# A change to a kernel

A Trainium2 kernel in raw Bass. Each change is traced through the code before it is run; then its result is given, and at the end why.

## The inputs

From the reference program:

~~~python
D_MODEL = 1024
BATCH = 1
SEQ = 1024
DEPTH = 1
GRID_W = 64
CTX_LEN = 256
HEAD_DIM = 64
DIFF_HEADS = 4
DIFF_V_DIM = 2 * HEAD_DIM
GQA_HEADS = 8
GQA_KV_HEADS = 2
MIX_WIDTH = DIFF_HEADS * DIFF_V_DIM + GQA_HEADS * HEAD_DIM
IN_SIZES = (DIFF_HEADS * 2 * HEAD_DIM, DIFF_HEADS * 2 * HEAD_DIM, DIFF_HEADS * DIFF_V_DIM,
            GQA_HEADS * HEAD_DIM, GQA_KV_HEADS * HEAD_DIM, GQA_KV_HEADS * HEAD_DIM)
IN_WIDTH = sum(IN_SIZES)
ROPE_THETA = 10000.0
Q_BLOCK = 128
N_EXPERTS = 64
N_GROUPS = 8
TOPK_GROUPS = 4
TOP_K = 8
EXPERT_DIM = 256
SHARED_DIM = 256
ROUTED_SCALE = 2.5
EXPERT_BLOCK = 256
N_MOD = 6
EPS = 1e-6
kernel_name = "hybrid_diffattn_gqa_moe_dit_block"
_drawn_inputs = setup_inputs
def setup_inputs(seed: int = 0) -> dict:
    key = jax.random.key(seed)
    ks = jax.random.split(key, 32)
    f32 = jnp.float32
    def nrm(k, shape, scale):
        return jax.random.normal(k, shape, f32) * scale
    def gain(k, shape):
        return 1.0 + 0.1 * jax.random.normal(k, shape, f32)
    L, D = DEPTH, D_MODEL
    return {
        "x": nrm(ks[0], (BATCH, SEQ, D), 1.0),
        "c": nrm(ks[1], (BATCH, D), 1.0),
        "ctx": nrm(ks[2], (BATCH, CTX_LEN, D), 1.0),
        "c_ctx": nrm(ks[3], (D,), 1.0),
        "w_mod": nrm(ks[4], (L, D, N_MOD * D), D ** -0.5),
        "b_mod": nrm(ks[5], (L, N_MOD * D), 0.02),
        "g_pre_mix": gain(ks[6], (L, D)),
        "g_post_mix": gain(ks[7], (L, D)),
        "w_in": nrm(ks[8], (L, D, IN_WIDTH), D ** -0.5),
        "q_norm_g": gain(ks[9], (L, HEAD_DIM)),
        "k_norm_g": gain(ks[10], (L, HEAD_DIM)),
        "lambda_q1": nrm(ks[11], (L, HEAD_DIM), 0.1),
        "lambda_k1": nrm(ks[12], (L, HEAD_DIM), 0.1),
        "lambda_q2": nrm(ks[13], (L, HEAD_DIM), 0.1),
        "lambda_k2": nrm(ks[14], (L, HEAD_DIM), 0.1),
        "subln_g": gain(ks[15], (L, DIFF_V_DIM)),
        "w_out": nrm(ks[16], (L, MIX_WIDTH, D), MIX_WIDTH ** -0.5),
        "g_pre_ffn": gain(ks[17], (L, D)),
        "g_post_ffn": gain(ks[18], (L, D)),
        "w_router": nrm(ks[19], (L, D, N_EXPERTS), D ** -0.5),
        "router_bias": nrm(ks[20], (L, N_EXPERTS), 0.01),
        "w_exp_gate": nrm(ks[21], (L, N_EXPERTS, D, EXPERT_DIM), D ** -0.5),
        "w_exp_up": nrm(ks[22], (L, N_EXPERTS, D, EXPERT_DIM), D ** -0.5),
        "w_exp_down": nrm(ks[23], (L, N_EXPERTS, EXPERT_DIM, D), EXPERT_DIM ** -0.5),
        "w_sh_gate": nrm(ks[24], (L, D, SHARED_DIM), D ** -0.5),
        "w_sh_up": nrm(ks[25], (L, D, SHARED_DIM), D ** -0.5),
        "w_sh_down": nrm(ks[26], (L, SHARED_DIM, D), SHARED_DIM ** -0.5),
    }
def setup_inputs(seed=0):
    import zlib
    import numpy as np
    out = dict(_drawn_inputs(seed))
    spreads = {}
    factors = {}
    for name, (base, spread) in spreads.items():
        noise = np.random.default_rng([zlib.crc32(name.encode()), seed]).standard_normal(out[name].shape)
        drawn = base * np.exp(spread * noise) if base else spread * noise
        out[name] = __import__('jax').numpy.asarray(drawn.astype(out[name].dtype))
    for name, factor in factors.items():
        out[name] = (out[name] * factor).astype(out[name].dtype)
    return out
~~~

## The kernel

This version passes the check below. Parts that the changes do not touch are left out, as marked.

~~~python
import math
from contextlib import ExitStack
import numpy as np
import concourse.bass as bass
from concourse import mybir
F32 = mybir.dt.float32
F32R = mybir.dt.float32r
BF16 = mybir.dt.bfloat16
I32 = mybir.dt.int32
U32 = mybir.dt.uint32
ALU = mybir.AluOpType
ACT = mybir.ActivationFunctionType
AX = mybir.AxisListType
P = 128
D = 1024
KD = D // P
SEQ, CTX = 1024, 256
NT, NC = SEQ // P, CTX // P
KT_N = NT + NC
KEYS = SEQ + CTX
HD = 64
DH, GH, GKV = 4, 8, 2
NP = 8
NH = 2 * NP
QKW = 1664
NHEADS = QKW // HD
VW = 640
INW = 2304
E, FE = 64, 256
# ... lines 30 to 35 left out
DIFF_V = 2 * HD
NBLK = SEQ * TOPK // P + E
WS = 4
NPC = 6
SCALE = HD ** -0.5
# ... lines 41 to 47 left out
    def sem(self, st, name):
        return st.enter_context(self.nc.semaphore(name))
def chain(eng, s, start=0):
    n = [0]
    def step(ins):
        n[0] += 1
        ins.then_inc(s, 1)
        eng.wait_ge(s, start + n[0])
    step.n = n
    return step
A1, B1, A1C, B1C = range(4)
A2, B2, G1, G2 = range(4)
def modulation(b, a, ident, rows1, rows, nlam, mhalf, w_in, s_win):
    nc = b.nc
    SL, SW = 2, 512
    NS = 6 * D // SW
    with ExitStack() as ph:
# ... lines 65 to 72 left out
        lamv = b.sb(ph, "lambda_vecs", [P, 4, HD])
        lamj = b.sb(ph, "lambda_prod", [P, 2, HD])
# ... lines 75 to 79 left out
        s_exp = b.sem(ph, "m_exp")
# ... lines 81 to 87 left out
        s_dve = b.sem(ph, "m_dve")
        block = ph.enter_context(nc.Block())
        NSMALL = 2 + 1 + 4 + 4
        def half_row(n):
            r, h = divmod(n, 2)
# ... lines 93 to 110 left out
        def _(act):
# ... lines 112 to 114 left out
            for j, g in enumerate(("g_pre_mix", "g_post_mix", "g_pre_ffn", "g_post_ffn")):
                act.dma_start(grow[:, j], a[g].broadcast_to([2, D])).then_inc(s_small, 16)
            for j, v in enumerate(("lambda_q1", "lambda_k1", "lambda_q2", "lambda_k2")):
                act.dma_start(lamv[:, j], a[v].broadcast_to([P, HD])).then_inc(s_small, 16)
            act.wait_ge(s_c, 32)
            act.activation(sg[:], cs[:], ACT.Exp, scale=-1.0).then_inc(s_exp, 1)
            act.wait_ge(s_lam, 1)
            act.activation(lamt[:, 2:4], lamt[:, 0:2], ACT.Exp).then_inc(s_exp, 1)
            for n in range(1, 16, 2):
                act.wait_ge(s_bc, n + 1)
                act.activation(half_row(n), ps[:, n % 8], ACT.Copy).then_inc(s_out, 1)
        @block.vector
        def _(dve):
            step = chain(dve, s_dve)
            dve.wait_ge(s_c, 32)
            dve.wait_ge(s_exp, 1)
# ... lines 131 to 136 left out
            nc.vector.tensor_reduce(lamt[:, 0:2], lamj[:], AX.X, ALU.add).then_inc(s_lam, 1)
            dve.wait_ge(s_exp, 2)
            step(nc.vector.tensor_tensor(lamt[:, 4:5], lamt[:, 3:4], lamt[:, 2:3], ALU.subtract))
            step(nc.vector.tensor_scalar_add(nlam[:], lamt[:, 4:5], -LAM_INIT))
            mflat = mrow[:].rearrange("c s d -> c (s d)")
            with dve.Fori(0, NS // SL) as i:
                for u in range(SL):
                    dve.wait_ge(s_prod, i * SL + u + 1)
                    at = i * (SL * SW) + u * SW
                    nc.vector.tensor_tensor(mflat[:, ds(at, SW)], ps[0:2, u], brow[:, ds(at, SW)], ALU.add).then_inc(s_row, 1)
# ... lines 147 to 155 left out
        def _(pe):
# ... lines 157 to 169 left out
            for n in range(16):
                r, h = divmod(n, 2)
# ... lines 172 to 176 left out
def projections(b, a, ident, rows, mhalf, w_in, s_win, vv, qT_d, kT_d):
    nc = b.nc
    TURNS = KT_N // 2
    with ExitStack() as ph:
        kT = b.sb(ph, "kT", [P, 5, KEYS])
        xt = [b.sb(ph, f"x_tile{u}", [P, D]) for u in range(2)]
        hT = [b.sb(ph, f"hT{u}", [P, KD, P]) for u in range(2)]
        qk = b.sb(ph, "qk_rows", [P, QKW])
        t1 = b.sb(ph, "rope_a", [P, QKW])
        t2 = b.sb(ph, "rope_b", [P, QKW])
        rt = [b.sb(ph, f"rope_table{u}", [P, 2, HD]) for u in range(2)]
        junk = b.sb(ph, "square_out", [P, D], BF16)
        ssq = b.sb(ph, "sum_squares", [P, 2, 2])
        hss = b.sb(ph, "head_squares", [P, 32])
        gq = b.sb(ph, "q_gain", [P, HD])
        gk = b.sb(ph, "k_gain", [P, HD])
        qTs = b.sb(ph, "qT_stage", [P, NP, P])
        psT = b.pb(ph, "ps_transpose", [P, 3, 512])
        psC = b.pb(ph, "ps_chunk", [P, 5, 512])
        s_x = [b.sem(ph, f"x_loaded{u}") for u in range(2)]
        s_rt = [b.sem(ph, f"rope_loaded{u}") for u in range(2)]
        s_gain = b.sem(ph, "gain_loaded")
        s_sq = b.sem(ph, "sum_square")
        s_h = b.sem(ph, "h_ready")
        s_T = b.sem(ph, "group_transposed")
        s_Te = b.sem(ph, "group_out")
        s_ch = b.sem(ph, "chunk_done")
        s_che = b.sem(ph, "chunk_out")
        s_rh = b.sem(ph, "h_rstd")
        s_hv = b.sem(ph, "head_mean_square")
        s_rr = b.sem(ph, "head_rstd")
# ... lines 208 to 213 stand in the diff
              (2048, 256, [(0, 128, "qk", 1536), (128, 128, "v", 512)]),
              (0, 512, [(0, 512, "qk", 0)]), (1536, 512, [(0, 512, "gq", 512)])]
        HG, QG = (0, 6), (2, 8)
        NGR = 12
        def skipped(i, c):
            return isinstance(i, int) and i == 0 and c >= 3
        def first_qk(i, u):
            return TURNS * NGR + 4 * u if isinstance(i, int) and i == TURNS - 1 else (i + 1) * NGR + QG[u]
        QKG = [([1024 + j * P for j in range(4)], "k", 0), ([1536], "k", 4),
               ([j * P for j in range(4)], "q", 0), ([512 + j * P for j in range(4)], "q", 4)]
        xa, rope = a["tokens"], a["k_rope"]
        @block.sync
        def _(sp):
            sp.dma_start(gq[:], a["q_norm_g"].broadcast_to([P, HD])).then_inc(s_gain, 16)
            sp.dma_start(gk[:], a["k_norm_g"].broadcast_to([P, HD])).then_inc(s_gain, 16)
            for u in range(2):
                sp.dma_start(xt[u][:], xa[u * P:(u + 1) * P, :]).then_inc(s_x[u], 16)
                sp.dma_start(rt[u][:], rope[u * P:(u + 1) * P]).then_inc(s_rt[u], 16)
            def store(i, u):
                sp.wait_ge(s_Te, first_qk(i, u) + 4)
                for h in range(2):
                    sp.dma_start(qT_d[ds(i * 2 + u, 1), :, :, h].rearrange("o p j n -> (o p) j n"),
                                 qTs[h * HD:(h + 1) * HD]).then_inc(s_qd, 16)
            def turn(i, first=False):
                for u in range(2):
                    sp.wait_ge(s_T, i * NGR + (HG[u] + 2))
                    sp.dma_start(xt[u][:], xa[ds(i * (2 * P) + (2 + u) * P, P), :]).then_inc(s_x[u], 16)
                    if not first:
                        store(i - 1, u)
                for u in range(2):
                    sp.wait_ge(s_rope, i * 2 + (u + 1))
                    sp.dma_start(rt[u][:], rope[ds(i * (2 * P) + (2 + u) * P, P)]).then_inc(s_rt[u], 16)
# ... lines 246 to 257 stand in the diff
                act.wait_ge(s_x[u], i * 16 + 16)
                if not (isinstance(i, int) and i + u == 0):
                    act.wait_ge(s_sq, i * 2 + u)
                act.activation(junk[:], xt[u][:], ACT.Square, scale=D ** -0.5, accum_out=ssq[:, u, 0:1]).then_inc(s_sq, 1)
            def out_h(i, u):
                for g in range(2):
                    act.wait_ge(s_T, i * NGR + (HG[u] + g + 1))
                    act.activation(hT[u][:, 4 * g:4 * g + 4], psT[:, (HG[u] + g) % 3].rearrange("p (k n) -> p k n", k=4),
                                   ACT.Copy).then_inc(s_Te, 5 if isinstance(i, int) and i == 0 and g == 1 else 1)
            def out_chunk(i, u, c):
                if skipped(i, c):
                    return
                act.wait_ge(s_ch, i * 10 + (5 * u + c + 1))
                if c == 1 and u == 1:
                    act.wait_ge(s_rope, i * 2 + 1)
                if c == 1 and u == 0 and not (isinstance(i, int) and i == 0):
                    act.wait_ge(s_rope, i * 2)
                for o, w, kind, at in CH[c][2]:
                    src = psC[:, c, o:o + w]
                    if kind == "gq":
                        src = src.rearrange("p (a j d) -> p a j d", a=2, d=HD)
                        dst = qk[:, at:at + w].rearrange("p (j a d) -> p a j d", a=2, d=HD)
                    elif kind == "qk":
                        dst = qk[:, at:at + w]
                    else:
                        dst = vv[:, ds(i * 2 + u, 1), at:at + w].rearrange("p o n -> p (o n)")
                    ins = act.activation(dst, src, ACT.Copy)
                ins.then_inc(s_che, 3 if skipped(i, 3) and c == 2 else 1)
            def out_qk(i, u, first=False):
                for g, (cols, kind, at) in enumerate(QKG):
                    n = g + (4 * u if isinstance(i, int) and i == TURNS - 1 else QG[u])
                    act.wait_ge(s_T, first_qk(i, u) + (g + 1))
                    w = len(cols) * P
                    src = psT[:, n % 3, 0:w].rearrange("p (k n) -> p k n", n=P)
                    if kind == "k":
                        dst = kT[:, at:at + len(cols), ds(i * (2 * P) + u * P, P)]
                    else:
                        dst = qTs[:, at:at + 4]
                        if at == 0 and (u == 1 or not first):
                            act.wait_ge(s_qd, i * 64 + 32 * u)
                    act.activation(dst, src, ACT.Copy).then_inc(s_Te, 1)
            def turn(i, first=False, second=False, last=False):
                for u in range(2):
# ... lines 301 to 303 left out
                    if not first:
# ... lines 305 to 311 left out
            turn(0, first=True)
            turn(1, second=True)
            with act.Fori(2, TURNS - 1) as i:
                turn(i)
            turn(TURNS - 1, last=True)
            out_qk(TURNS - 1, 0)
            out_qk(TURNS - 1, 1)
        @block.gpsimd
        def _(pool):
# ... lines 321 to 338 left out
            with pool.Fori(0, TURNS - 1) as i:
                turn(i, False)
            turn(TURNS - 1, True)
        @block.vector
        def _(dve):
            HEAD, STEPS = 3, 2 * (1 + 6 + 1)
# ... lines 345 to 350 left out
            def rotary(step, u, i):
                dve.wait_ge(s_che, i * 10 + (5 * u + 5))
                ctx = isinstance(i, int) and i == 0
                if u == 1:
                    dve.wait_ge(s_T, first_qk(i, 0) + 4)
# ... lines 356 to 359 left out
                nh0 = (QKW - at0) // HD
                for at, nh, gain, hs in normed:
                    X = qk[:, at:at + nh * HD].rearrange("p (h d) -> p h d", d=HD)
                    J = t2[:, at:at + nh * HD].rearrange("p (h d) -> p h d", d=HD)
                    step(nc.vector.scalar_tensor_tensor(J, X, 1.0 / HD, X, ALU.mult, ALU.mult))
                    ins = nc.vector.tensor_reduce(hss[:, hs:hs + nh], J, AX.X, ALU.add)
                ins.then_inc(s_hv, 1)
                dve.wait_ge(s_rr, i * 2 + (u + 1))
                for at, nh, gain, hs in normed:
                    X = qk[:, at:at + nh * HD].rearrange("p (h d) -> p h d", d=HD)
                    r = hss[:, 16 + hs:16 + hs + nh]
                    step(nc.vector.tensor_tensor(X, X, r.unsqueeze(2).broadcast_to([P, nh, HD]), ALU.mult))
                    step(nc.vector.tensor_tensor(X, X, gain[:].unsqueeze(1).broadcast_to([P, nh, HD]), ALU.mult))
                dve.wait_ge(s_rt[u], i * 16 + 16)
                cosb = rt[u][:, 0:1, :].broadcast_to([P, nh0, HD])
                nc.vector.tensor_tensor(t1[:, at0:].rearrange("p (h d) -> p h d", d=HD),
                                        qk[:, at0:].rearrange("p (h d) -> p h d", d=HD), cosb, ALU.mult)
                for f in range(2):
# ... lines 378 to 380 left out
                    for s_ in range(2):
                        ins = nc.vector.tensor_tensor(T5[:, :, s_], X5[:, :, 1 - s_],
                                                      S5[:, s_:s_ + 1].broadcast_to([P, nh0, 16]), ALU.mult)
                step(ins)
                nc.vector.tensor_tensor(t1[:, at0:], t1[:, at0:], t2[:, at0:], ALU.add).then_inc(s_rope, 1)
            def turn(i, last, base):
                step = chain(dve, s_dve, base)
# ... lines 388 to 392 left out
                assert step.n[0] == (10 if isinstance(i, int) and i == 0 else 14 if last else STEPS), step.n[0]
            dve.wait_ge(s_gain, 32)
            step = chain(dve, s_dve)
# ... lines 396 to 400 left out
            with dve.Fori(1, TURNS - 1) as i:
                turn(i, False, i * STEPS + (HEAD - 6))
            turn(TURNS - 1, True, (TURNS - 1) * STEPS + (HEAD - 6))
        @block.tensor
        def _(pe):
            def bank_free(i, n):
                if isinstance(i, int) and i * NGR + n < 3:
                    return
                pe.wait_ge(s_Te, i * NGR + (n - 2))
# ... lines 410 to 417 left out
            def chunks(i, u):
                for c, (src, w, _) in enumerate(CH):
                    if skipped(i, c):
                        continue
                    if c == 0:
                        pe.wait_ge(s_Te, i * NGR + (HG[u] + 2))
                    if not (isinstance(i, int) and i == 0 and u == 0):
                        pe.wait_ge(s_che, i * 10 + (5 * (u - 1) + c + 1))
                    for k in range(KD):
                        last = nc.tensor.matmul(psC[:, c, 0:w], hT[u][:, k], w_in[:, k, src:src + w],
                                                start=(k == 0), stop=(k == KD - 1))
                    last.then_inc(s_ch, 3 if skipped(i, 3) and c == 2 else 1)
            def t_qk(i, u):
                pe.wait_ge(s_rope, i * 2 + (u + 1))
                for g, (cols, _, _) in enumerate(QKG):
                    n = g + (4 * u if isinstance(i, int) and i == TURNS - 1 else QG[u])
                    pe.wait_ge(s_Te, first_qk(i, u) + (g - 2))
                    for k, c in enumerate(cols):
                        last = nc.tensor.transpose(psT[:, n % 3, k * P:(k + 1) * P], t1[:, c:c + P], ident[:])
                    last.then_inc(s_T, 1)
            def turn(i, first=False):
                for u in range(2):
                    t_h(i, u)
                    if not first:
                        t_qk(i - 1, u)
                    chunks(i, u)
            pe.wait_ge(s_win, 16)
            turn(0, True)
            with pe.Fori(1, TURNS) as i:
                turn(i)
            t_qk(TURNS - 1, 0)
            t_qk(TURNS - 1, 1)
# ... lines 450 to 456 stand in the diff
        q2 = b.sb(ph, "q_high_low", [P, 2, NP * P], F32R)
        ks = b.sb(ph, "k_twice", [P, 3, KEYS])
        kh = b.sb(ph, "k_high", [P, NKH, KEYS], F32R)
        kl = b.sb(ph, "k_low", [P, NKH, KEYS], F32R)
        pr = b.sb(ph, "probs", [P, 2, KEYS])
        pT = b.sb(ph, "probsT", [P, 2, KT_N, P])
        mx = b.sb(ph, "chunk_max", [P, 4, 4])
        nb = b.sb(ph, "neg_max", [P, 4])
        sm = b.sb(ph, "chunk_sum", [P, 4, 4])
        rs = b.sb(ph, "row_scale", [P, 8])
        o1 = b.sb(ph, "o_first", [P, DIFF_V])
        o2 = b.sb(ph, "o_diff", [P, DIFF_V])
        oj = b.sb(ph, "o_square", [P, DIFF_V])
        ob = b.sb(ph, "o_tile", [P, D])
        sg = b.sb(ph, "sub_gain", [P, DIFF_V])
        psS = b.pb(ph, "ps_scores", [P, 3, 512])
        psP = b.pb(ph, "ps_probsT", [P, 3, 512])
        psO = b.pb(ph, "ps_out", [P, 2, 512])
# ... lines 475 to 481 stand in the diff
        s_kpl = b.sem(ph, "k_low_by_pool")
        s_g = b.sem(ph, "sub_gain_loaded")
        s_qk = b.sem(ph, "scores_chunk")
        s_nb = b.sem(ph, "neg_max_ready")
        s_exp = b.sem(ph, "probs_chunk")
        s_tp = b.sem(ph, "probsT_chunk")
        s_pta = b.sem(ph, "probsT_by_act")
        s_ptd = b.sem(ph, "probsT_by_dve")
        s_pv = b.sem(ph, "pv_done")
        s_of = b.sem(ph, "o_bank_read")
        s_ov = b.sem(ph, "o_mean_square")
        s_or = b.sem(ph, "o_rstd")
        s_ob = b.sem(ph, "o_part")
        s_od = b.sem(ph, "o_stored")
        s_obfree = b.sem(ph, "o_tile_free")
        s_carry = b.sem(ph, "a_carry")
        s_dve = b.sem(ph, "a_dve")
# ... lines 499 to 504 stand in the diff
        def q_low(dve, t, h):
            dve.wait_ge(s_qh[h], t + 1)
            nc.vector.tensor_tensor(q2[HD:P, h], qd[HD:P, h], q2[HD:P, h].bitcast(F32), ALU.subtract).then_inc(s_ql[h], 1)
        @block.sync
        def _(sp):
            sp.dma_start(sg[:], a["subln_g"].broadcast_to([P, DIFF_V])).then_inc(s_g, 16)
            def load_q(tile, h):
# ... lines 512 to 532 stand in the diff
                    load_q(i + (NC + 1), h)
            sp.wait_ge(s_ql[0], NT)
            load_q(NC, 0)
        @block.gpsimd
# ... lines 537 to 546 stand in the diff
                    nc.gpsimd.tensor_tensor(rs[:, 5:6], rs[:, 3:4], mhalf[:, 0:1], ALU.pow).then_inc(s_or, 1)
                pool.wait_ge(s_ob, i * DH + DH)
                pool.wait_ge(s_of, i * NH + (NH + 2))
                pool.sem_inc(s_carry, 1)
                pool.dma_start(o_d[ds(i * P, P), :], ob[:]).then_inc(s_od, 16)
                pool.wait_ge(s_od, i * 16 + 16)
                pool.sem_inc(s_obfree, 1)
        @block.scalar
# ... lines 555 to 579 stand in the diff
                        act.wait_ge(s_qk, i * C3 + C3 // 2)
                        q_high(act, i + 1, 0)
        @block.vector
        def _(dve):
            dve.sem_inc(s_of, 2)
            dve.wait_ge(s_g, 16)
            first = chain(dve, s_dve)
# ... lines 587 to 607 stand in the diff
                    r = rs[:, 0:1]
                    step(nc.vector.reduce_sum(r, sm[:, k % 4, 0:3], AX.X))
                    step(nc.vector.reciprocal(rs[:, 1:2], r))
                    r = rs[:, 1:2]
                    if p < DH and h == 0:
                        nc.vector.tensor_scalar_mul(o1[:], psO[:, k % 2, 0:DIFF_V], r).then_inc(s_of, 1)
                    elif p < DH:
                        step(nc.vector.tensor_tensor(rs[:, 2:3], r, nlam[:], ALU.mult))
                        dve.wait_ge(s_of, i * NH + (k + 2))
                        nc.vector.scalar_tensor_tensor(o2[:], psO[:, k % 2, 0:DIFF_V], rs[:, 2:3], o1[:], ALU.mult, ALU.add).then_inc(s_of, 1)
                        dve.wait_ge(s_of, i * NH + (k + 3))
                        nc.vector.tensor_tensor_reduce(out=oj[:], in0=o2[:], in1=o2[:], scale=1.0 / DIFF_V, scalar=EPS,
                                                       op0=ALU.mult, op1=ALU.add, accum_out=rs[:, 3:4]).then_inc(s_ov, 1)
                        dve.wait_ge(s_or, i * DH + (p + 1))
                        nc.vector.scalar_tensor_tensor(ob[:, p * DIFF_V:(p + 1) * DIFF_V], o2[:], rs[:, 5:6], sg[:],
                                                       ALU.mult, ALU.mult).then_inc(s_ob, 1)
                    else:
# ... lines 625 to 688 stand in the diff
    with ExitStack() as ph:
        w_o = b.sb(ph, "w_out_sb", [P, KD, D])
        w_r = b.sb(ph, "w_router_sb", [P, KD, E])
        w_g = b.sb(ph, "w_shared_gu", [P, KD, 2 * FE])
        w_d = b.sb(ph, "w_shared_down", [P, 2, D])
        bias = b.sb(ph, "router_bias_row", [P, E])
        ot = [b.sb(ph, f"o_in{u}", [P, D]) for u in range(2)]
        xr = [b.sb(ph, f"x_in{u}", [P, D]) for u in range(2)]
        oT = [b.sb(ph, f"oT{u}", [P, KD, P]) for u in range(2)]
        hT = [b.sb(ph, f"h2T{u}", [P, KD, P]) for u in range(2)]
        h2 = [b.sb(ph, f"h2_row{u}", [P, D]) for u in range(2)]
        tmp = b.sb(ph, "row_tmp", [P, D])
        rwb = b.sb(ph, "weight_piece", [P, 3, E], BF16)
        yb = [b.sb(ph, f"y_shared{u}", [P, D]) for u in range(2)]
        aT = b.sb(ph, "act_T", [P, 2, P])
        ga = [b.sb(ph, f"gate_a{u}", [P, FE]) for u in range(2)]
        gb = b.sb(ph, "gate_b", [P, FE])
        junk = b.sb(ph, "square_junk", [P, D], BF16)
        ms = b.sb(ph, "mean_squares", [P, 2, 8])
        sc = b.sb(ph, "scores", [P, 2, E])
        rw = b.sb(ph, "router_work", [P, 6, E])
        g8 = b.sb(ph, "group_top", [P, NG, 8])
        r8 = b.sb(ph, "router_small", [P, 6, 8])
        psT = b.pb(ph, "ps_t", [P, 2, 512])
        psY = b.pb(ph, "ps_y", [P, 4, 512])
        psR = b.pb(ph, "ps_r", [P, 512])
        psG = b.pb(ph, "ps_g", [P, 512])
        S = {n: b.sem(ph, "r_" + n) for n in (
            "weights", "T", "Te", "proj", "sqP", "rs1", "x1", "sqX", "rs2", "h2", "logit", "expR", "gu", "expG",
            "act", "down", "yout", "routed", "h2_stored", "y_stored", "dve", "pool", "hold", "carry")}
        s_o = [b.sem(ph, f"o_loaded{u}") for u in range(2)]
# ... lines 720 to 725 left out
        def _(sp):
# ... lines 727 to 729 left out
            with sp.Fori(0, TURNS - 1) as i:
# ... lines 731 to 736 left out
        def _(pool):
            with pool.Fori(0, TURNS) as i:
# ... lines 739 to 761 left out
        def _(act):
# ... lines 763 to 767 left out
            act.dma_start(bias[:], a["router_bias"].broadcast_to([P, E])).then_inc(S["weights"], 16)
# ... lines 769 to 771 left out
            with act.Fori(0, TURNS) as i:
                def out_T(dst, n, w=4):
                    act.wait_ge(S["T"], i * GR + (n + 1))
                    act.activation(dst, psT[:, n % 2, 0:w * P].rearrange("p (k n) -> p k n", n=P), ACT.Copy).then_inc(S["Te"], 1)
                def squares(u):
                    for h in range(2):
                        act.wait_ge(S["proj"], i * 4 + (2 * u + h + 1))
                        act.activation(junk[:, h * 512:(h + 1) * 512], psY[:, 2 * u + h], ACT.Square, scale=D ** -0.5,
                                       accum_out=ms[:, u, h:h + 1]).then_inc(S["sqP"], 1)
                    act.wait_ge(S["sqP"], i * 4 + (2 * u + 2))
                    act.wait_ge(S["x1"], i * 2 + (u + 1))
                    act.activation(junk[:], x1[:, ds(i * 2 + u, 1)].rearrange("p o n -> p (o n)"), ACT.Square,
                                   scale=D ** -0.5, accum_out=ms[:, u, 5:6]).then_inc(S["sqX"], 1)
                    act.wait_ge(S["sqX"], i * 2 + (u + 1))
                def exps(u):
                    act.wait_ge(S["logit"], i * 2 + (u + 1))
                    act.activation(sc[:, u], psR[:, 0:E], ACT.Exp, scale=-1.0).then_inc(S["expR"], 1)
                    act.wait_ge(S["gu"], i * 2 + (u + 1))
                    act.activation(ga[u][:], psG[:, 0:FE], ACT.Exp, scale=-1.0).then_inc(S["expG"], 1)
                def y_out(u):
                    for h in range(2):
                        act.wait_ge(S["down"], i * 4 + (2 * u + h + 1))
                        ins = act.activation(yb[u][:, h * 512:(h + 1) * 512], psY[:, 2 * u + h], ACT.Copy)
                    ins.then_inc(S["yout"], 1)
# ... lines 796 to 802 left out
                exps(0)
                for g in range(2):
                    out_T(hT[1][:, 4 * g:4 * g + 4], GHT[1] + g)
                exps(1)
# ... lines 807 to 812 left out
        def _(dve):
            STEPS = 2 * (2 + 3 + 23)
# ... lines 815 to 817 left out
            with dve.Fori(0, TURNS) as i:
                step = chain(dve, S["dve"], i * STEPS)
                def residual(u):
                    X = x1[:, ds(i * 2 + u, 1)].rearrange("p o n -> p (o n)")
# ... lines 822 to 825 left out
                    nc.vector.tensor_tensor(X, tmp[:], xr[u][:], ALU.add).then_inc(S["x1"], 1)
                    dve.wait_ge(S["rs2"], i * 2 + (u + 1))
                    dve.wait_ge(S["x1"], i * 2 + (u + 1))
                    step(nc.vector.scalar_tensor_tensor(tmp[:], X, ms[:, u, 7:8], rows[:, A2], ALU.mult, ALU.mult))
# ... lines 830 to 839 left out
                def route(u):
                    def steph(ins):
                        step(ins)
# ... lines 843 to 847 left out
                    steph(nc.vector.tensor_tensor(sel, s, bias[:], ALU.add))
                    for g in range(NG):
                        ins = nc.vector.max(g8[:, g], sel[:, g * 8:(g + 1) * 8])
                    step(ins)
# ... lines 852 to 867 left out
                    step(nc.vector.tensor_tensor_reduce(out=W, in0=s, in1=rw[:, 3], scale=1.0, scalar=0.0, op0=ALU.mult,
                                                        op1=ALU.add, accum_out=r8[:, 1, 0:1]))
                    step(nc.vector.reciprocal(r8[:, 1, 1:2], r8[:, 1, 0:1]))
                    step(nc.vector.tensor_scalar(W, W, r8[:, 1, 1:2], ROUTED_SCALE, ALU.mult, ALU.mult))
                    EN = entry[:, ds(i * 2 + u, 1)].rearrange("p o e c -> p (o e) c")
                    for c in range(3):
                        step(nc.vector.tensor_copy(rwb[:, c], W))
                        ins = nc.vector.tensor_copy(EN[:, :, 2 + c], rwb[:, c])
                        if c < 2:
                            step(nc.vector.tensor_tensor(W, W, rwb[:, c], ALU.subtract))
                    ins.then_inc(S["routed"], 1)
# ... lines 879 to 884 left out
                assert step.n[0] == STEPS, step.n[0]
        @block.tensor
        def _(pe):
            pe.wait_ge(S["weights"], NW * 16)
            with pe.Fori(0, TURNS) as i:
# ... lines 890 to 932 left out
def routing_tables(b, a, ident, entry, mask, rank, tab):
    nc = b.nc
    with ExitStack() as ph:
        before = b.sb(ph, "before", [P, P])
        part = b.sb(ph, "partition", [P, 1])
# ... lines 938 to 952 left out
        s_dve = b.sem(ph, "t_dve")
        block = ph.enter_context(nc.Block())
        @block.sync
        def _(sp):
            sp.dma_start(before[:], a["k_before"]).then_inc(s_ld, 16)
            sp.dma_start(part[:], a["k_part"]).then_inc(s_ld, 16)
        @block.gpsimd
        def _(pool):
# ... lines 961 to 964 left out
            nc.gpsimd.tensor_copy(entry[:, :, :, 1].rearrange("p t e -> p (t e)"), part[:].broadcast_to([P, NT * E]))
        @block.vector
        def _(dve):
            step = chain(dve, s_dve)
# ... lines 969 to 987 left out
            step(nc.vector.tensor_tensor(pcl, part[:], lastb, ALU.min))
# ... lines 989 to 991 left out
            step(nc.vector.reduce_sum(cl[:, 0:1], cmp, AX.X))
            step(nc.vector.reduce_sum(st, t0, AX.X))
            step(nc.vector.reduce_sum(cl[:, 2:3], t1, AX.X))
            step(nc.vector.tensor_tensor(cl[:, 1:2], part[:], st, ALU.subtract))
            step(nc.vector.tensor_scalar_min(cl[:, 1:2], cl[:, 1:2], 8.0))
            step(nc.vector.tensor_scalar(t2, od, part[:], None, ALU.is_le))
            step(nc.vector.reduce_sum(cl[:, 3:4], t2, AX.X))
            step(nc.vector.tensor_scalar_add(p3, part[:], -(WS - 1.0)))
            step(nc.vector.tensor_scalar(t3, od, p3, None, ALU.is_le))
            step(nc.vector.tensor_tensor(t3, t3, nbk, ALU.mult))
            step(nc.vector.reduce_sum(cl[:, 4:5], t3, AX.X))
# ... lines 1003 to 1029 left out
def experts(b, a, ident, entry, rank, tab, h2_d, y_d):
    nc = b.nc
    RING = 8
    with ExitStack() as ph:
# ... lines 1034 to 1036 left out
        part = b.sb(ph, "partition_p", [P, 2])
# ... lines 1038 to 1057 left out
        S = {n: b.sem(ph, "e_" + n) for n in (
            "const", "oh", "pieces", "piecesout", "tok", "xT", "hT", "gu", "exp", "act", "aTp",
            "aT", "dn", "y0", "y1", "target", "scat", "scatok", "landed", "dve", "carry", "zeroed")}
# ... lines 1061 to 1063 left out
        def read(eng, c, at, hi):
            return eng.value_load(tab[0:1, c, ds(at, 1)], min_val=0, max_val=hi)
# ... lines 1066 to 1072 left out
        def _(sp):
            sp.dma_start(count[:], a["k_count"]).then_inc(S["const"], 16)
            sp.dma_start(part[:, 0:1], a["k_part"]).then_inc(S["const"], 16)
# ... lines 1076 to 1082 left out
            with sp.Fori(0, E // WS) as i:
                for u in range(WS):
                    n = i * WS + (u + 1)
                    with sp.If(n < loaded):
                        done = read(sp, 4, n, NBLK)
                        sp.wait_ge(S["dn"], done * 2 + 1)
# ... lines 1089 to 1096 left out
        def _(pool):
            def gather(n, u, first=False):
                pool.wait_ge(S["tok"], n + 1)
                if not first:
# ... lines 1101 to 1125 left out
        def _(act):
            def out_x(n):
                for g in range(2):
                    act.wait_ge(S["xT"], n * 2 + (g + 1))
                    act.activation(hT[:, 4 * g:4 * g + 4], psX[:, g].rearrange("p (k n) -> p k n", n=P), ACT.Copy).then_inc(S["hT"], 1)
            def out_exp(n):
                act.wait_ge(S["gu"], n + 1)
                act.activation(ga[:], psG[:, 0:FE], ACT.Exp, scale=-1.0).then_inc(S["exp"], 1)
            def out_a(n):
                act.wait_ge(S["aTp"], n + 1)
                act.activation(aT[:], psA[:, 0:2 * P].rearrange("p (k n) -> p k n", n=P), ACT.Copy).then_inc(S["aT"], 1)
            def body(i, n, u):
# ... lines 1138 to 1141 left out
                act.activation(yb[u][:, 0:512], psY[:, 0], ACT.Copy, scale=wn[:, u:u + 1]).then_inc(S["y0"], 1)
# ... lines 1143 to 1150 left out
        def _(dve):
            HEAD, STEPS = 1 + 4 * 6 + 3, 3 + 6 + 1
            dve.wait_ge(S["const"], 32)
            dve.sem_inc(S["y1"], 1)
            first = chain(dve, S["dve"])
            first(nc.vector.tensor_scalar_add(part[:, 1:2], part[:, 0:1], float(SEQ)))
# ... lines 1157 to 1163 left out
            def indices(n, turn, u, step, head=False):
# ... lines 1165 to 1167 left out
                at = n & (RING - 1)
                W, T = wr[:, ds(at, 1)], sr[:, ds(at, 1)]
                step(nc.vector.scalar_tensor_tensor(tk[:, 0:1], pc[:, 0:1], float(P), pc[:, 1:2], ALU.mult, ALU.add))
                step(nc.vector.tensor_scalar(tk[:, 1:2], pc[:, NPC - 1:NPC], -1.0, 1.0, ALU.mult, ALU.add))
                step(nc.vector.tensor_tensor(tk[:, 1:2], tk[:, 1:2], part[:, 1:2], ALU.mult))
# ... lines 1173 to 1184 left out
            def body(i, n, u):
                step = chain(dve, S["dve"], n * STEPS + HEAD)
# ... lines 1187 to 1194 left out
                assert step.n[0] == STEPS
            one_hot(0, True)
            indices(0, 0, 0, first, True)
            one_hot(1)
            indices(1, 0, 1, first, True)
            one_hot(2)
            indices(2, 1, 0, first)
            one_hot(3)
            gate(0, first)
            indices(3, 1, 1, first)
            one_hot(4)
            assert first.n[0] == HEAD
# ... lines 1207 to 1264 left out
def final(b, a, rows, mhalf, x1, y_d, out):
    nc = b.nc
    with ExitStack() as ph:
# ... lines 1268 to 1275 left out
        s_dve = b.sem(ph, "f_dve")
# ... lines 1277 to 1287 left out
        def _(act):
            for t in range(NT):
# ... lines 1290 to 1292 left out
                act.activation(junk[:, t % 2], yt[:, t], ACT.Square, scale=D ** -0.5, accum_out=ms[:, 0, t:t + 1]).then_inc(s_sq, 1)
# ... lines 1294 to 1301 left out
        def _(dve):
            step = chain(dve, s_dve)
# ... lines 1304 to 1309 left out
def program(nc, a, out):
    b = Build(nc)
    qT_d = nc.dram_tensor("qT_scratch", [KT_N, HD, NP, 2, P], F32).ap()
    kT_d = nc.dram_tensor("kT_scratch", [5, P, KEYS], F32).ap()
# ... lines 1314 to 1316 left out
    with ExitStack() as top:
# ... lines 1318 to 1322 left out
        with ExitStack() as kv:
            with ExitStack() as ph:
# ... lines 1325 to 1327 left out
                vv = b.sb(kv, "values", [P, KT_N, VW])
                projections(b, a, ident, rows1, mhalf, w_in, s_win, vv, qT_d, kT_d)
            attention(b, a, ident, nlam, mhalf, vv, qT_d, kT_d, o_d)
# ... lines 1331 to 1339 left out
def rope_table():
    n = HD // 4
# ... lines 1342 to 1344 left out
    t = np.zeros((KEYS, 2, HD), np.float32)
# ... lines 1346 to 1373 left out
~~~

## The check

Each version is built for the chip and then run in the instruction-level simulator with its race detector on. The run must end, and the outputs must be finite and agree with the reference within bounds. A version can fail by a data race, a semaphore race, a deadlock, NaN or inf, wrong values, a read of memory that it has not written, or a refusal by the build. The simulator fills memory that was never written with NaN and refuses most reads of bytes that still belong to an earlier tile.

## Change 1, to the kernel above

~~~diff
--- before.py
+++ after.py
@@ -208,6 +208,7 @@
         s_pool = b.sem(ph, "p_pool")
         s_rope = b.sem(ph, "rope_done")
         s_qd = b.sem(ph, "qT_stored")
+        s_kd = b.sem(ph, "kT_stored")
         s_dve = b.sem(ph, "p_dve")
         block = ph.enter_context(nc.Block())
         CH = [(1024, 512, [(0, 512, "v", 0)]), (512, 512, [(0, 512, "qk", 1024)]),
@@ -246,12 +247,14 @@
             turn(0, True)
             with sp.Fori(1, TURNS - 1) as i:
                 turn(i)
+            done = (TURNS - 1) * 2 * P
             for t in (TURNS - 2, TURNS - 1):
                 for u in range(2):
                     store(t, u)
-            sp.wait_ge(s_Te, first_qk(TURNS - 1, 1) + 4)
-            sp.dma_start(kT_d.rearrange("j p n -> p j n"), kT[:]).then_inc(s_qd, 16)
-            sp.wait_ge(s_qd, KT_N * 32 + 16)
+                cols = slice(0, done) if t == TURNS - 2 else slice(done, KEYS)
+                sp.dma_start(kT_d[:, :, cols].rearrange("j p n -> p j n"), kT[:, :, cols]).then_inc(s_kd, 16)
+            sp.wait_ge(s_qd, KT_N * 32)
+            sp.wait_ge(s_kd, 32)
         @block.scalar
         def _(act):
             def square(i, u):
@@ -450,7 +453,7 @@
 def attention(b, a, ident, nlam, mhalf, vv, qT_d, kT_d, o_d):
     nc = b.nc
     NKH = 10
-    NAD = 6
+    NAD = 4
     CW = [(0, 512), (512, 512), (1024, 256)]
     with ExitStack() as ph:
         qd = b.sb(ph, "q_twice", [P, 2, NP * P])
@@ -475,7 +478,8 @@
         s_q = [b.sem(ph, f"qT_loaded{h}") for h in range(2)]
         s_qh = [b.sem(ph, f"q_high_ready{h}") for h in range(2)]
         s_ql = [b.sem(ph, f"q_low_ready{h}") for h in range(2)]
-        s_ks = [b.sem(ph, f"k_loaded{h}") for h in range(3)]
+        s_ka = [b.sem(ph, f"k_loaded{h}") for h in range(NAD)]
+        s_ks = [b.sem(ph, f"k_slot_loaded{h}") for h in range(3)]
         s_kh = b.sem(ph, "k_high_ready")
         s_kl = b.sem(ph, "k_low_ready")
         s_kph = b.sem(ph, "k_high_by_pool")
@@ -499,6 +503,8 @@
         block = ph.enter_context(nc.Block())
         C3 = 3 * NH
         HALF = NP // 2
+        def first_k(hd):
+            return (pr if hd < 2 else pT[:].rearrange("p a t n -> p a (t n)"))[:, hd % 2]
         def q_high(act, t, h):
             act.wait_ge(s_q[h], t * 32 + 32)
             act.activation(q2[:, h], qd[:, h], ACT.Copy).then_inc(s_qh[h], 1)
@@ -512,21 +518,20 @@
                 for r in range(2):
                     sp.dma_start(qd[r * HD:(r + 1) * HD, h].rearrange("p (j a n) -> p j a n", j=HALF, a=2),
                                  qT_d[ds(tile, 1), :, h * HALF:(h + 1) * HALF].rearrange("o p j a n -> (o p) j a n")).then_inc(s_q[h], 16)
-            def load_k(hd, slot):
+            def load_k(hd):
                 p, h = divmod(hd, 2)
                 for r in range(2):
-                    sp.dma_start(ks[r * HD:(r + 1) * HD, slot], kT_d[p, h * HD:(h + 1) * HD, :]).then_inc(s_ks[slot], 16)
-            load_k(0, 0)
+                    rr = slice(r * HD, (r + 1) * HD)
+                    dst, s_ = (first_k(hd)[rr], s_ka[hd]) if hd < NAD else (ks[rr, hd % 3], s_ks[hd % 3])
+                    sp.dma_start(dst, kT_d[p, h * HD:(h + 1) * HD, :]).then_inc(s_, 16)
+            load_k(0)
             load_q(NC, 0)
-            load_k(1, 1)
-            load_k(NAD, 2)
-            for hd in range(2, NAD):
-                sp.wait_ge(s_kl, hd - 1)
-                load_k(hd, hd % 2)
+            for hd in range(1, NAD + 3):
+                load_k(hd)
             load_q(NC, 1)
-            for hd in range(NAD + 1, NKH):
-                sp.wait_ge(s_kpl, hd - NAD)
-                load_k(hd, 2)
+            for hd in range(NAD + 3, NKH):
+                sp.wait_ge(s_kpl, hd - NAD - 2)
+                load_k(hd)
             with sp.Fori(0, NT - 1) as i:
                 for h in range(2):
                     sp.wait_ge(s_ql[h], i + 1)
@@ -537,10 +542,10 @@
         def _(pool):
             pool.sem_inc(s_obfree, 1)
             for hd in range(NAD, NKH):
-                pool.wait_ge(s_ks[2], (hd - NAD) * 32 + 32)
-                nc.gpsimd.tensor_copy(kh[:, hd], ks[:, 2]).then_inc(s_kph, 1)
+                pool.wait_ge(s_ks[hd % 3], (hd - NAD) // 3 * 32 + 32)
+                nc.gpsimd.tensor_copy(kh[:, hd], ks[:, hd % 3]).then_inc(s_kph, 1)
                 pool.wait_ge(s_kph, hd - NAD + 1)
-                nc.gpsimd.tensor_tensor(kl[:, hd], ks[:, 2], kh[:, hd].bitcast(F32), ALU.subtract).then_inc(s_kpl, 1)
+                nc.gpsimd.tensor_tensor(kl[:, hd], ks[:, hd % 3], kh[:, hd].bitcast(F32), ALU.subtract).then_inc(s_kpl, 1)
             with pool.Fori(0, NT) as i:
                 for p in range(DH):
                     pool.wait_ge(s_ov, i * DH + (p + 1))
@@ -555,25 +560,24 @@
         def _(act):
             act.sem_inc(s_exp, 3)
             for hd in range(NAD):
-                act.wait_ge(s_ks[hd % 2], (hd // 2) * 32 + 32)
-                act.activation(kh[:, hd], ks[:, hd % 2], ACT.Copy).then_inc(s_kh, 1)
+                act.wait_ge(s_ka[hd], 32)
+                act.activation(kh[:, hd], first_k(hd), ACT.Copy).then_inc(s_kh, 1)
                 if hd == 0:
                     q_high(act, 0, 0)
+            def exps(i, k):
+                act.wait_ge(s_nb, i * NH + (k + 1))
+                for j, (o, w) in enumerate(CW):
+                    act.activation(pr[:, k % 2, o:o + w], psS[:, j, 0:w], ACT.Exp, bias=nb[:, k % 4:k % 4 + 1],
+                                   scale=SCALE, accum_out=sm[:, k % 4, j:j + 1]).then_inc(s_exp, 1)
+            exps(0, 0)
             with act.Fori(0, NT) as i:
-                def exps(k):
-                    act.wait_ge(s_nb, i * NH + (k + 1))
-                    for j, (o, w) in enumerate(CW):
-                        act.activation(pr[:, k % 2, o:o + w], psS[:, j, 0:w], ACT.Exp, bias=nb[:, k % 4:k % 4 + 1],
-                                       scale=SCALE, accum_out=sm[:, k % 4, j:j + 1]).then_inc(s_exp, 1)
-                exps(0)
                 for k in range(NH):
                     for j in (0, 2):
                         o, w = CW[j]
                         act.wait_ge(s_tp, i * C3 + (3 * k + j + 1))
                         act.activation(pT[:, k % 2, o // P:(o + w) // P], psP[:, j, 0:w].rearrange("p (t n) -> p t n", n=P),
                                        ACT.Copy).then_inc(s_pta, 1)
-                    if k + 1 < NH:
-                        exps(k + 1)
+                    exps(i, k + 1)
                     if k == 2:
                         q_high(act, i, 1)
                     if k == 10:
@@ -587,21 +591,22 @@
             first(nc.vector.tensor_scalar_mul(sg[:], sg[:], 1.0 - LAM_INIT))
             for hd in range(NAD):
                 dve.wait_ge(s_kh, hd + 1)
-                nc.vector.tensor_tensor(kl[:, hd], ks[:, hd % 2], kh[:, hd].bitcast(F32), ALU.subtract).then_inc(s_kl, 1)
+                nc.vector.tensor_tensor(kl[:, hd], first_k(hd), kh[:, hd].bitcast(F32), ALU.subtract).then_inc(s_kl, 1)
                 if hd == 0:
                     q_low(dve, 0, 0)
             STEPS = NH * 3 + DH * (2 + 3) + GH * 2
+            def maxes(step, i, k):
+                for j, (o, w) in enumerate(CW):
+                    dve.wait_ge(s_qk, i * C3 + (3 * k + j + 1))
+                    ins = nc.vector.reduce_max(mx[:, k % 4, j:j + 1], psS[:, j, 0:w], AX.X)
+                    if j == 1:
+                        step(ins)
+                step(ins)
+                step(nc.vector.reduce_max(mx[:, k % 4, 3:4], mx[:, k % 4, 0:3], AX.X))
+                nc.vector.tensor_scalar_mul(nb[:, k % 4:k % 4 + 1], mx[:, k % 4, 3:4], -SCALE).then_inc(s_nb, 1)
+            maxes(first, 0, 0)
             with dve.Fori(0, NT) as i:
-                step = chain(dve, s_dve, i * STEPS + 1)
-                def maxes(k):
-                    for j, (o, w) in enumerate(CW):
-                        dve.wait_ge(s_qk, i * C3 + (3 * k + j + 1))
-                        ins = nc.vector.reduce_max(mx[:, k % 4, j:j + 1], psS[:, j, 0:w], AX.X)
-                        if j == 1:
-                            step(ins)
-                    step(ins)
-                    step(nc.vector.reduce_max(mx[:, k % 4, 3:4], mx[:, k % 4, 0:3], AX.X))
-                    nc.vector.tensor_scalar_mul(nb[:, k % 4:k % 4 + 1], mx[:, k % 4, 3:4], -SCALE).then_inc(s_nb, 1)
+                step = chain(dve, s_dve, i * STEPS + 4)
                 def finish(k):
                     p, h = divmod(k, 2)
                     dve.wait_ge(s_pv, i * NH + (k + 1))
@@ -625,64 +630,66 @@
                         j = p - DH
                         at = 512 + (j + 4 * h) * HD
                         nc.vector.tensor_scalar_mul(ob[:, at:at + HD], psO[:, k % 2, 0:HD], r).then_inc(s_of, 1)
-                maxes(0)
                 for k in range(NH):
-                    if k + 1 < NH:
-                        maxes(k + 1)
+                    maxes(step, i, k + 1)
                     o, w = CW[1]
                     dve.wait_ge(s_tp, i * C3 + (3 * k + 2))
                     nc.vector.tensor_copy(pT[:, k % 2, o // P:(o + w) // P], psP[:, 1, 0:w].rearrange("p (t n) -> p t n", n=P)).then_inc(s_ptd, 1)
-                    if k == 1:
+                    if k == 2:
                         dve.wait_ge(s_obfree, i + 1)
-                    if k >= 1:
-                        finish(k - 1)
+                    if k >= 2:
+                        finish(k - 2)
                     if k == 3:
                         q_low(dve, i, 1)
                     if k == 11:
                         q_low(dve, i + 1, 0)
+                finish(NH - 2)
                 finish(NH - 1)
                 assert step.n[0] == STEPS, step.n[0]
         @block.tensor
         def _(pe):
+            def qk_(i, k):
+                p, h = divmod(k % NH, 2)
+                hd = min(p, 4) * 2 + h
+                if k % 8 == 0:
+                    pe.wait_ge(s_ql[(k // 8) % 2], i + (k // NH + 1))
+                if hd < NAD:
+                    pe.wait_ge(s_kl, hd + 1)
+                else:
+                    pe.wait_ge(s_kpl, hd - NAD + 1)
+                at = (k % 8) * P
+                for j, (o, w) in enumerate(CW):
+                    pe.wait_ge(s_exp, i * C3 + (3 * k + j + 1))
+                    for part in (kh, kl):
+                        last = nc.tensor.matmul(psS[:, j, 0:w], q2[:, (k // 8) % 2, at:at + P], part[:, hd, o:o + w],
+                                                start=(part is kh), stop=(part is kl))
+                    last.then_inc(s_qk, 1)
+            def pv(i, k):
+                p, h = divmod(k, 2)
+                c, w = (p * DIFF_V, DIFF_V) if p < DH else (512 + h * HD, HD)
+                for t in range(KT_N):
+                    if t == 0:
+                        pe.wait_ge(s_of, i * NH + (k + 1))
+                        pe.wait_ge(s_pta, i * (2 * NH) + (2 * k + 1))
+                    if t == 4:
+                        pe.wait_ge(s_ptd, i * NH + (k + 1))
+                    if t == 8:
+                        pe.wait_ge(s_pta, i * (2 * NH) + (2 * k + 2))
+                    last = nc.tensor.matmul(psO[:, k % 2, 0:w], pT[:, k % 2, t], vv[:, t, c:c + w],
+                                            start=(t == 0), stop=(t == KT_N - 1))
+                last.then_inc(s_pv, 1)
+            qk_(0, 0)
             with pe.Fori(0, NT) as i:
-                def qk_(k):
-                    p, h = divmod(k, 2)
-                    hd = min(p, 4) * 2 + h
-                    if k % 8 == 0:
-                        pe.wait_ge(s_ql[k // 8], i + 1)
-                    if hd < NAD:
-                        pe.wait_ge(s_kl, hd + 1)
-                    else:
-                        pe.wait_ge(s_kpl, hd - NAD + 1)
-                    at = (k % 8) * P
-                    for j, (o, w) in enumerate(CW):
-                        pe.wait_ge(s_exp, i * C3 + (3 * k + j + 1))
-                        for part in (kh, kl):
-                            last = nc.tensor.matmul(psS[:, j, 0:w], q2[:, k // 8, at:at + P], part[:, hd, o:o + w],
-                                                    start=(part is kh), stop=(part is kl))
-                        last.then_inc(s_qk, 1)
-                qk_(0)
                 for k in range(NH):
-                    if k + 1 < NH:
-                        qk_(k + 1)
+                    qk_(i, k + 1)
                     for j, (o, w) in enumerate(CW):
                         pe.wait_ge(s_exp, i * C3 + (3 * k + j + 4))
                         for t in range(w // P):
                             last = nc.tensor.transpose(psP[:, j, t * P:(t + 1) * P], pr[:, k % 2, o + t * P:o + (t + 1) * P], ident[:])
                         last.then_inc(s_tp, 1)
-                    p, h = divmod(k, 2)
-                    c, w = (p * DIFF_V, DIFF_V) if p < DH else (512 + h * HD, HD)
-                    for t in range(KT_N):
-                        if t == 0:
-                            pe.wait_ge(s_of, i * NH + (k + 1))
-                            pe.wait_ge(s_pta, i * (2 * NH) + (2 * k + 1))
-                        if t == 4:
-                            pe.wait_ge(s_ptd, i * NH + (k + 1))
-                        if t == 8:
-                            pe.wait_ge(s_pta, i * (2 * NH) + (2 * k + 2))
-                        last = nc.tensor.matmul(psO[:, k % 2, 0:w], pT[:, k % 2, t], vv[:, t, c:c + w],
-                                                start=(t == 0), stop=(t == KT_N - 1))
-                    last.then_inc(s_pv, 1)
+                    if k >= 1:
+                        pv(i, k - 1)
+                pv(i, NH - 1)
 def output_and_router(b, a, ident, rows, mhalf, x1, entry, mask, o_d, h2_d, y_d):
     nc = b.nc
     TURNS = NT // 2
~~~

### Trace

1. The hunks, in order.
 - Projections: new semaphore `s_kd`. The single `kT` store becomes two, on column ranges 0:1024 and 1024:1280. The end waits become `s_qd` at 320 and `s_kd` at 32.
 - Attention: `NAD` goes from 6 to 4. There are four semaphores `s_ka`, and `s_ks` stays at three. `first_k` stages heads 0 and 1 in `pr` and heads 2 and 3 in `pT`.
 - sync: `load_k(hd)` chooses its own slot, and the waits on `s_kpl` are shifted.
 - gpsimd: `ks[:, hd % 3]` with waits on `s_ks[hd % 3]`.
 - scalar: `exps(0, 0)` is hoisted, and `exps(i, k + 1)` runs for every k.
 - vector: `maxes` is hoisted and rotated, the chain base becomes `i * STEPS + 4`, and `finish` lags by two.
 - tensor: `qk_` is rotated, and `pv` is moved one trip later, after the transposes of the next head.

2. The `kT` store. With `TURNS` = 5, `done` is 1024. `store(3, 1)` waits for `s_Te` at `first_qk(3, 1) + 4` = 48 + 8 + 4 = 60. ACT's turn 4 emits 2 + 4 + 2 + 4 = 12 groups on top of 48, so 60 covers `out_qk(3, 1)`, which writes columns 896 to 1023. For t = 4 the wait is 60 + 4 + 4 = 68, the last group. Increments: `s_qd` gets 10 * 32 = 320, and `s_kd` gets 2 * 16 = 32. The two column ranges are disjoint from what ACT is still writing. This closes.

3. Slots of `ks`. Heads 4 to 9 use slots 1, 2, 0, 1, 2, 0. Pool waits 32 for heads 4 to 6 and 64 for heads 7 to 9. The reload of head 7 waits for `s_kpl` at 7 - 4 - 2 = 1, which is the completed subtract of head 4. Heads 8 and 9 wait for 2 and 3, the subtracts of heads 5 and 6. Each reload is ordered after its slot's last reader, and head 4's own load has already been waited for by Pool.

4. Do the borrowed `pr` and `pT` get overwritten while the keys are still needed? `exps(0, 0)` writes `pr[:, 0]` after `s_nb` reaches 1. That increment comes from DVE's `maxes(first, 0, 0)`, issued after all four `kl` subtracts. The Trainium skill's PSUM page calls the VectorE queue strict FIFO. For head 0 there is also a direct chain, as `qk_(0, 0)` waits `s_kl` at 1. The first `pT` write waits `s_tp` at 1, whose transposes wait for `exps(0, 0)`. It therefore also comes after the subtracts of heads 2 and 3. The ACT reads precede on ACT and were waited for through `s_kh`. The DMA writes are waited for by `s_ka[hd]` at 32. Closed.

5. Rotation counts. The first chain has 1 step for `sg` and 3 in `maxes`, giving base 4. Each tile has 16 `maxes` * 3 = 48, plus 4 * 5, plus 8 * 2, which equals `STEPS`. On the last tile `qk_(7, 16)` waits `s_ql[0]` at 7 + 2 = 9. The `q_low(dve, 8, 0)` at k = 11 supplies it, fed by `load_q(NC, 0)` at the end of sync, the ninth load of `s_q[0]`. `exps(7, 16)` waits `s_nb` at 129, and DVE makes 1 + 128 = 129. The surplus head uses real data. No hang here.

6. Slots of the lagged `finish`. `exps(i, k + 1)` overwrites the `sm` slot of head k - 3. Its `s_nb` comes from DVE trip k, after `finish(k - 3)` in trip k - 1. For `psO`, `pv(i, k - 1)` waits `s_of` at k (tile 0), which is 2 initial plus the finishes up to k - 3. That is the previous user of bank (k - 1) % 2. `finish(k - 2)` needs `pv(k - 2)`, issued in PE trip k - 1. No cycle appears.

7. `pT` reuse. ACT writes `pT[:, k % 2]` after `s_tp` of head k. On PE those transposes follow `pv(i, k - 2)`, and the TensorE page says that MATMULs start and end in program order. DVE's chunk 1 waits likewise. This closes.

8. `psP` reuse. Each head's transposes write the same three banks, `psP[:, j, ...]`, with no alternation by k. What frees bank j before head k's transposes? In the old loop, `pv` of head k - 1 came first on PE. Its waits were `s_pta` at 2k - 1 and 2k, and `s_ptd` at k. They covered all three copies out of `psP`.

9. In the new loop, PE trip 1 of tile 0 issues `qk_(0, 2)`, then the transposes of head 1, and only then `pv(0, 0)`. PE trip 0 has no `pv` at all, because of `if k >= 1`. The only wait before the transposes is `pe.wait_ge(s_exp, i * C3 + (3 * k + j + 4))`, which is 8 for k = 1, j = 1: chunk 1 of `exps(0, 1)`.

10. Banks 0 and 2. ACT copies `psP[:, 0]` and `psP[:, 2]` of head 0 in its trip 0, then runs `exps(0, 1)`. An `s_exp` increment of `exps(0, 1)` therefore follows both copies in ACT's FIFO. These two banks close through `exps(i, k + 1)`.

11. Bank 1. Its reader is DVE: `nc.vector.tensor_copy(pT[:, k % 2, ...], psP[:, 1, 0:w]...)`, which increments `s_ptd`. In DVE trip 0 it stands after `maxes(step, 0, 1)`. The last instruction of that `maxes` increments `s_nb` to 2, and this releases `exps(0, 1)` on ACT. So `exps(0, 1)` depends on an instruction in front of the copy, not on the copy. From there: `s_nb` 2, `exps(0, 1)` chunk 1, `s_exp` 8, transposes of head 1 into `psP[:, 1]`. Nothing in that chain follows the copy.

12. Could another wait cover it? `qk_(0, 2)` waits `s_kl` and `s_exp` only. `s_kl` counts instructions from before the loop. The ACT waits inside trip 0 are on `s_tp`, incremented by PE. `s_ptd` is read only in `pv`; `s_ptd` at 1 is waited for by `pv(0, 0)`, after the transposes of head 1. DVE's next `s_nb` belongs to `maxes(0, 2)`, which releases `exps(0, 2)`, too late. So the DVE read of `psP` bank 1 (head 0) and the PE write of the same bank (head 1) are unordered.

13. The same holds in a middle trip. For k = 5, `pv(i, 3)` in PE trip 4 waits `s_ptd` at `i * NH + 4`, the copy of head 3. The copy of head 4 is unordered with head 5's transposes. For k = 0 of a later tile, `pv(i, NH - 1)` has waited for everything, so that trip is safe. The fault thus recurs for heads 1 to 15 of each tile.

14. Which result is met first? The copy will often be done before `exps` chunk 1 ends, so values may well come out right. The missing edge is independent of timing, though, and the PSUM page says that TensorE writing and VectorE reading the same bank × quadrant together is a collision that hardware does not arbitrate. Deadlock, semaphore counts, staging buffers and the rotated surplus head all closed above. Shapes of `first_k` slices are [P, 1280], matching `kT_d` rows of `KEYS`. The forecast is a data race on `psP[:, 1]`, first between the DVE copy of head 0 and the transposes of head 1.

Verdict before the run: it fails with a data race (chance of passing: 5 in 100).

### Result

The version failed with a data race.

~~~text
PsumBankConflict: PSUM bank conflict (core 0): PE WRITE(ps_probsT) and the earlier DVE READ(ps_probsT) both use PSUM bank 4, partitions 0-31, and nothing orders them: the earlier instruction is DVE instruction #203 and engine PE is only synchronized with DVE instructions through #202.
Prior Instruction I-1824 : DVE TensorCopy wait:S[probsT_chunk]>=R[DVE_tmp_1821] out=[dt.float32@probsT_set+512:[[2560, 128], [1, 512]]] in=[dt.float32@ps_probsT_set+512:[[1536, 128], [1, 512]]]  update:S[probsT_by_dve]++1
Current Instruction I-2522 :  PE Matmult wait:S[probs_chunk]>=R[PE_tmp_2506] out=[dt.float32@ps_probsT_set+512:[[1536, 128], [1, 128]]] in=[dt.float32@ident_set:[[128, 128], [1, 128]], dt.float32@probs_set+1792:[[2560, 128], [1, 128]]] start_tensor_calc=True stop_tensor_calc=True is_transpose=True tile_size=(128, 128) tile_position=(0, 0) 
~~~

## Trying a fix

Steps 11 and 12 found it. DVE #203, the `TensorCopy` updating `probsT_by_dve`, reads `ps_probsT` at offset 512; PE is synchronized only through #202. PE's `Matmult`, waiting on `probs_chunk`, writes that bank. The transposes for j = 1 need `s_ptd` at `i * NH + k`.

~~~diff
--- before.py
+++ after.py
@@ -685,4 +685,6 @@
                     for j, (o, w) in enumerate(CW):
                         pe.wait_ge(s_exp, i * C3 + (3 * k + j + 4))
+                        if j == 1:
+                            pe.wait_ge(s_ptd, i * NH + k)
                         for t in range(w // P):
                             last = nc.tensor.transpose(psP[:, j, t * P:(t + 1) * P], pr[:, k % 2, o + t * P:o + (t + 1) * P], ident[:])
~~~

Count `i * NH + k` includes the copy of head k - 1, so all of bank 1's reads precede its next transposes; banks 0 and 2 stay covered by `s_exp`. The copy needs only scores of head k and transposes of head k - 1, both issued in PE's previous trip, so no cycle forms. For k = 0 the earlier `pv` already met the count. The main risk is a second fault hidden by the first; the recounts of `sm`, `psO` and `pT` show none. Chance of passing: 88 in 100.

The patched version passed the check.

The pass confirms that the added wait orders every read of bank 1 before its next transposes. It was not run on a chip. The patch cures the fault and keeps the rotation. Since PE issues in order, the wait also puts head k's bank-2 transposes and the first matmuls of `pv(i, k - 1)` behind that copy, not only the bank-1 transposes.

The forecast's "needs only" is false: DVE queue order also puts the copy behind earlier waits, such as `s_pv` in `finish(k - 4)`. For k = 0 of tile 0 there is no "earlier `pv`"; the wait is for 0.

## Why change 1 failed

The rule comes from the Trainium skill's PSUM page: a TensorE write and a VectorE read of one bank × quadrant need ordering. In the earlier kernel, `pv` of head k - 1 stood before head k's transposes, and its wait on `s_ptd` protected bank 1.

A chip has the same missing order: the PSUM page reports wrong data and an error on an overlap, and an early write could replace unread data (not run).

The trace in hindsight. The verdict before the run was right. Steps 11 and 12 decided it: the copy stands after the `maxes` that releases `exps(0, 1)`, and no PE wait reads `s_ptd` before the transposes.

Step 9 is false in "The only wait before the transposes": `qk_(0, 2)` in front of them waits `s_kl` at 3 and `s_exp` at 7, 8 and 9. So all of `exps(0, 1)` gates the write, not only the chunk that brings the 8 in step 11's chain. The time that the copy has, in step 14, therefore runs at least to the end of chunk 2.

Step 12 is false in "The ACT waits inside trip 0 are on `s_tp`": `exps(0, 1)` also waits `s_nb` at 2, as step 11 says.

The patched version's pass supports the closed staging and count steps in the simulator. Step 2's ACT group order rested partly on left-out lines.

To carry over. When a software-pipelining change moves a consumer such as `pv` behind the next producer, list the waits that move with it, and check that each PSUM bank's last reader on another engine is still waited for before the bank is rewritten.
